# A change to a kernel

A Trainium2 kernel in raw Bass. Each change is traced through the code before it is run; then its result is given, and at the end why.

## The inputs

From the reference program:

~~~python
D_MODEL = 1024
BATCH = 1
SEQ = 1024
DEPTH = 1
DEC_BATCH = 1
DEC_SEQ = 64
PAST_LEN = 512
CHUNK = 64
D_CONV = 1024
CONV_W = 3
N_HEADS = 16
N_KV_HEADS = 4
HEAD_DIM = 64
GQA_GROUP = N_HEADS // N_KV_HEADS
WINDOW = 128
WINDOW_CHUNKS = WINDOW // CHUNK
ROPE_THETA = 10000.0
ATTN_SCALE = HEAD_DIM ** -0.5
N_EXPERTS = 64
TOP_K = 8
N_EXPERT_GROUPS = 8
TOPK_GROUPS = 4
D_EXPERT = 256
D_SHARED = 256
ROUTED_SCALE = 2.5
DISPATCH_BLOCK = 128
EPS = 1e-6
Q_DIM = N_HEADS * HEAD_DIM
KV_DIM = N_KV_HEADS * HEAD_DIM
SPLITS = (D_CONV, D_CONV, D_CONV, Q_DIM, KV_DIM, KV_DIM, D_MODEL, D_MODEL)
D_IN = sum(SPLITS)
kernel_name = 'hybrid_stream_conv_swa_moe_step'
_drawn_inputs = setup_inputs
def setup_inputs(seed: int = 0) -> dict:
    key = jax.random.key(seed)
    ks = jax.random.split(key, 24)
    def nrm(k, shape, s):
        return jax.random.normal(k, shape, jnp.float32) * s
    L = DEPTH
    return {
        'x_prompt': nrm(ks[0], (BATCH, SEQ, D_MODEL), 1.0),
        'x_sample': nrm(ks[1], (DEC_BATCH, DEC_SEQ, D_MODEL), 1.0),
        'cache_k': nrm(ks[2], (L, DEC_BATCH, WINDOW, N_KV_HEADS, HEAD_DIM), 1.0),
        'cache_v': nrm(ks[3], (L, DEC_BATCH, WINDOW, N_KV_HEADS, HEAD_DIM), 1.0),
        'state_conv': nrm(ks[4], (L, DEC_BATCH, CONV_W - 1, D_CONV), 1.0),
        'c_prompt': nrm(ks[5], (BATCH, D_MODEL), 1.0),
        'c_sample': nrm(ks[6], (DEC_BATCH, D_MODEL), 1.0),
        'w_ada': nrm(ks[7], (L, D_MODEL, 6 * D_MODEL), 0.5 * D_MODEL ** -0.5),
        'b_ada': nrm(ks[8], (L, 6 * D_MODEL), 0.02),
        'w_in': nrm(ks[9], (L, D_MODEL, D_IN), D_MODEL ** -0.5),
        'w_conv': nrm(ks[10], (L, CONV_W, D_CONV), CONV_W ** -0.5),
        'w_conv_out': nrm(ks[11], (L, D_CONV, D_MODEL), D_CONV ** -0.5),
        'w_attn_o': nrm(ks[12], (L, Q_DIM, D_MODEL), Q_DIM ** -0.5),
        'attn_sinks': nrm(ks[13], (L, N_HEADS), 0.5),
        'w_mix_out': nrm(ks[14], (L, D_MODEL, D_MODEL), D_MODEL ** -0.5),
        'w_router': nrm(ks[15], (L, D_MODEL, N_EXPERTS), D_MODEL ** -0.5),
        'router_bias': nrm(ks[16], (L, N_EXPERTS), 0.01),
        'w_exp_gate': nrm(ks[17], (L, N_EXPERTS, D_MODEL, D_EXPERT), D_MODEL ** -0.5),
        'w_exp_up': nrm(ks[18], (L, N_EXPERTS, D_MODEL, D_EXPERT), D_MODEL ** -0.5),
        'w_exp_down': nrm(ks[19], (L, N_EXPERTS, D_EXPERT, D_MODEL), D_EXPERT ** -0.5),
        'w_sh_gate': nrm(ks[20], (L, D_MODEL, D_SHARED), D_MODEL ** -0.5),
        'w_sh_up': nrm(ks[21], (L, D_MODEL, D_SHARED), D_MODEL ** -0.5),
        'w_sh_down': nrm(ks[22], (L, D_SHARED, D_MODEL), D_SHARED ** -0.5),
        'final_gain': 1.0 + nrm(ks[23], (D_MODEL,), 0.02),
    }
def setup_inputs(seed=0):
    import zlib
    import numpy as np
    out = dict(_drawn_inputs(seed))
    spreads = {}
    factors = {'attn_sinks': 8.0, 'final_gain': 2.904}
    for name, (base, spread) in spreads.items():
        noise = np.random.default_rng([zlib.crc32(name.encode()), seed]).standard_normal(out[name].shape)
        drawn = base * np.exp(spread * noise) if base else spread * noise
        out[name] = __import__('jax').numpy.asarray(drawn.astype(out[name].dtype))
    for name, factor in factors.items():
        out[name] = (out[name] * factor).astype(out[name].dtype)
    return out
~~~

## The kernel

This version passes the check below. Parts that the changes do not touch are left out, as marked.

~~~python
import numpy as np
import concourse.bass as bass
from concourse import mybir
from contextlib import ExitStack
F32 = mybir.dt.float32
F32R = mybir.dt.float32r
BF16 = mybir.dt.bfloat16
I32 = mybir.dt.int32
ALU = mybir.AluOpType
ACT = mybir.ActivationFunctionType
AX = mybir.AxisListType
P = 128
D = 1024
KT = D // P
SEQ = 1024
DEC = 64
TOK = SEQ + DEC
NT = -(-TOK // P)
PAST = 512
CHUNK = 64
WINDOW = 128
NQ, NKV, HD = 16, 4, 64
HALF = HD // 2
SCALE = HD ** -0.5
NE, TOPK, NG, GS, TOPG = 64, 8, 8, 8, 4
DE = 256
DSH = 256
# ... lines 28 to 32 left out
NCH, CH = 4, TOK // 4
# ... lines 34 to 37 left out
NBP = MAX_BLOCKS + 5
NCOL = NBP
NTHR = -(-TOK // BLK)
KEY0 = 32768.0
NOWHERE = float(1 << 20)
SH1, SC1, G1, SH2, SC2, G2 = range(6)
C_ID = 0
C_TRI = C_ID + P
C_IP = C_TRI + P
# ... lines 47 to 76 left out
PIECE = KT * DE
# ... lines 78 to 87 left out
class Program:
# ... lines 89 to 102 left out
    def kept_sem(self, name):
        return self.top.enter_context(self.nc.semaphore(name))
# ... lines 105 to 111 left out
    def sb(self, name, shape, dt=F32):
        cm = self.nc.sbuf_tensor(name, shape, dt)
        t = cm.__enter__()
        self.live[name] = cm
        return t
    def alias(self, name, shape, dt):
        cm = self.nc.sbuf_tensor(name, shape, dt)
        t = cm.__enter__()
        cm.__exit__(None, None, None)
        return t
    def both(self, name, shape):
        rounded = self.alias(f"{name}_r", shape, F32R)
        return rounded, self.sb(name, shape)
    def load_ahead(self, sp, src, cols, sem):
        sp.dma_start(self.w_ahead[:, :, :], src[:, cols].rearrange("(k p) n -> p k n", p=P)).then_inc(sem, 16)
    def free(self, *names):
        for n in names:
            self.live.pop(n).__exit__(None, None, None)
    def build(self):
        nc = self.nc
        self.live = {}
        with self.top:
            self.con = self.sb("con", [P, C_END])
# ... lines 135 to 137 left out
            self.h2_rows = nc.dram_tensor("h2_rows", (TOK, D + NE), F32, kind="Internal").ap()
            self.x2_rows = nc.dram_tensor("x2_rows", (TOK, D), F32, kind="Internal").ap()
            self.sum_rows = nc.dram_tensor("sum_rows", (TOK, D), F32, kind="Internal").ap()
            self.loaded_con = self.kept_sem("loaded_con")
            self.stored = self.kept_sem("stored")
            self.n_stored = 0
            self.place_w = self.sb("place_w", [P, NCOL])
            self.place_x = self.sb("place_x", [P, NCOL], I32)
# ... lines 146 to 151 left out
            SHARED = DSH // P * (TOK + D)
            self.cv_split = self.alias("cv_split", [P, 8, D], F32R)[:, 2:8, :]
            shared = self.alias("shared", [P, SHARED], F32)
            self.mix_split = self.alias("mix_split", [P, 2, 2, KT, P], F32R)
            self.sh_a = shared[:, 0:DSH // P * TOK].rearrange("p (f n) -> p f n", n=TOK)
            self.sh_wd = shared[:, DSH // P * TOK:SHARED].rearrange("p (f n) -> p f n", n=D)
            self.oT_lo = self.cT_hi = self.alias("early_late_r", [P, KT, TOK], F32R)
            self.wqkv = self.alias("wqkv_r", [P, 2, KT, 512], F32R)
            early_late = self.sb("early_late", [P, NT * D])
            self.mix_room = early_late[:, SHARED:NT * D]
            self.n1_junk = early_late[:, 2 * KT * 512:NT * D]
            self.oT = early_late[:, 0:KT * TOK].rearrange("p (k n) -> p k n", k=KT)
            self.mix_room = early_late[:, SHARED:NT * D]
            self.cv_room = early_late[:, :]
            self.stage_dn = self.alias("ex_stage_dn", [P, 2, PIECE], F32)
            self.h_lo, self.hT = self.both("hT", [P, KT, TOK])
            self.oT_hi, self.cT = self.both("third", [P, KT, TOK])
            self.qT = self.cT[:, :, :].rearrange("p k n -> p (k n)").rearrange("p (n h q) -> p n h q", n=17, q=CHUNK)
            self.cT_lo, self.h2T = self.oT_hi, self.cT
# ... lines 171 to 180 left out
            self.front()
            self.end_stage()
            self.attention()
# ... lines 184 to 190 stand in the diff
            self.end_stage()
            self.branch("cv", C_GC, "w_conv_out", self.cT, self.cT_hi, self.cT_lo)
            self.end_stage()
            self.mix_and_route()
            self.end_stage()
            self.free("mT", "cv_small", "w_ahead", "fourth", "third", "hT", "early_late")
            self.sb("shared_again", [P, SHARED])
# ... lines 198 to 202 left out
    def front(self):
        nc, I = self.nc, self.I
        S = self.sem
# ... lines 206 to 209 left out
        x_loaded = [self.kept_sem(f"x_loaded{i}") for i in range(3)]
# ... lines 211 to 221 left out
        with ExitStack() as st:
            sb = lambda n, s, d=F32: st.enter_context(nc.sbuf_tensor(n, s, d))
            ps = lambda n, s, d=F32: st.enter_context(nc.psum_tensor(n, s, d))
# ... lines 225 to 227 left out
            PASSES = ((0, 0), (1, 0), (0, 1))
# ... lines 229 to 253 left out
            units = [(cb, t) for cb in range(3) for t in range(NT)]
            NU = len(units)
            NSTEP = 3 * KT
            LATER = range(NT - 1, NT - 1 + KT)
            with nc.Block() as block:
                @block.sync
                def _(sp):
# ... lines 261 to 313 left out
                def _(pool):
                    def rows(t):
                        R = rows_of(t)
                        if t == 2:
                            pool.wait_ge(ada_step, KT - 2)
                        if t >= 3:
                            pool.wait_ge(xn_ready, t - 2)
                        pool.dma_start(x[:R, t % 3, :], self.x_rows(t)).then_inc(x_loaded[t % 3], 16)
                    for t in range(5):
                        rows(t)
                    for t in range(NT):
                        v = slice(t * P, t * P + rows_of(t))
                        if 5 <= t + 3 < NT:
                            rows(t + 3)
                        pool.wait_ge(ev_a, t + 1)
                        pool.wait_ge(ev_v, t + 1)
                        pool.tensor_copy(self.h_hi[:, :, v], hT[:, :, v]).then_inc(h_hi_done, 1)
                        if t >= 2:
                            pool.wait_ge(h_hi_done, t + 1)
                            pool.tensor_tensor(self.h_lo[:, :, v], hT[:, :, v], self.h_hi[:, :, v].bitcast(F32),
                                               ALU.subtract).then_inc(h_lo_done, 1)
                @block.tensor
                def _(pe):
# ... lines 337 to 409 left out
                def _(dve):
# ... lines 411 to 485 left out
                    cols = pcol[:, :].rearrange("p (j c x) -> p c j x", c=4, x=32)
# ... lines 487 to 509 left out
                    for h in range(2):
                        half = slice(h * CHUNK, (h + 1) * CHUNK)
# ... lines 512 to 597 left out
    def attention(self):
        nc, I = self.nc, self.I
        S = self.sem
# ... lines 601 to 606 left out
        units = [(n, hf) for n in range(17) for hf in range(2)]
# ... lines 608 to 615 left out
        with ExitStack() as st:
            sb = lambda n, s, d=F32: st.enter_context(nc.sbuf_tensor(n, s, d))
            ps = lambda n, s, d=F32: st.enter_context(nc.psum_tensor(n, s, d))
# ... lines 619 to 636 left out
                def _(sp):
                    self.clear_old(sp)
                    self.load_ahead(sp, I["w_in"][0], slice(C_GA, C_GA + P), self.branch_w["at"])
                    sp.wait_ge(zero_set, 1)
                    for t in range(NT):
                        R = rows_of(t)
                        sp.dma_start(self.sum_rows[t * P:t * P + R, :].rearrange("r (a n) -> r a n", n=256),
                                     zero[:R, :].unsqueeze(1).to_broadcast([R, D // 256, 256])).then_inc(zeroed, 16)
                    sp.wait_ge(zeroed, 16 * NT)
                @block.gpsimd
                def _(pool):
                    pool.memset(zero[:, :], 0.0).then_inc(zero_set, 1)
# ... lines 649 to 762 left out
    def conv_branch(self):
        nc, I, O = self.nc, self.I, self.O
        S = self.sem
# ... lines 766 to 775 left out
        PASSES = ((0, 0), (0, 1), (1, 0))
        with ExitStack() as st:
            sb = lambda n, s, d=F32: st.enter_context(nc.sbuf_tensor(n, s, d))
            ps = lambda n, s, d=F32: st.enter_context(nc.psum_tensor(n, s, d))
# ... lines 780 to 788 left out
            ph = [ps(f"cv_ph{i}", [P, 3, 512]) for i in range(2)]
# ... lines 790 to 797 left out
            with nc.Block() as block:
                @block.sync
                def _(sp):
                    self.clear_old(sp)
                    def load(i, jj):
                        at = COLS[jj % 3] + jj // 3 * P
                        cols = slice(at, at + P) if isinstance(i, int) and i == 0 else bass.ds(i * 256 + at, P)
                        sp.dma_start(w[jj % 3][:, :, :], w_in[:, cols].rearrange("(k p) n -> p k n", p=P)).then_inc(w_loaded[jj % 3], 16)
                    for jj in range(1, 3):
                        load(0, jj)
                    def step(i, jjs):
                        for jj in jjs:
                            sp.wait_ge(w_lo, i * 6 + (jj + 1))
                            load(i, jj + 3)
                    with sp.Fori(0, KT // 2 - 1) as i:
                        step(i, range(6))
                    step(KT // 2 - 1, range(3))
                    sp.wait_ge(w_lo, 3 * KT - 2)
                    self.load_ahead(sp, w_in, slice(C_GC, C_GC + P), self.branch_w["cv"])
                    sp.wait_ge(tail_ev, 1)
                    for g, o in enumerate(("prompt_conv", "sample_conv")):
                        sp.dma_start(O[o][0, 0].rearrange("i (k p) -> (i k) p", p=P), trow[g * 16:(g + 1) * 16, :]).then_inc(self.stored, 16)
                    self.n_stored += 2
                @block.tensor
                def _(pe):
                    pe.wait_ge(small, 32)
                    pe.transpose(ph[0][:, 0, 0:40], rows[:, :], self.ident[0:40, 0:40]).then_inc(st_t, 1)
                    pe.wait_ge(st_ev, 1)
                    with pe.Fori(0, KT // 2) as i:
                        for s in range(2):
                            before = ((x_read, 0, 2), (b_read, 0, 2), (c_read, 1, 0)) if s == 0 else \
                                     ((x_read, 1, 2), (b_read, 1, 2), (c_read, 2, 0))
                            for x in range(3):
                                jj = 3 * s + x
                                sem, n, credit = before[x]
                                pe.wait_ge(sem, i * 2 + (n + credit))
                                pe.wait_ge(w_lo, i * 6 + (jj + 1))
                                for k in range(KT):
                                    for pw, px in PASSES:
                                        for c, (a, b) in enumerate(THIRDS):
                                            last = pe.matmul(ph[jj % 2][:, c, 0:b - a], wp[jj % 3][pw][:, k, :], h[px][:, k, a:b],
                                                             start=(k == 0 and (pw, px) == PASSES[0]),
                                                             stop=(k == KT - 1 and (pw, px) == PASSES[-1]))
                                last.then_inc(job, 1)
                    pe.wait_ge(tail_ready, 1)
                    pe.transpose(ph[0][0:32, 0, 0:P], tail[:, :], self.ident).then_inc(tail_t, 1)
                @block.scalar
                def _(act):
                    def split(i, jj):
                        act.wait_ge(w_loaded[jj % 3], i * 32 + (jj // 3 * 16 + 16))
                        act.copy(wp[jj % 3][0][:, :, :], w[jj % 3][:, :, :]).then_inc(w_hi, 1)
                    def step(i, last):
                        for jj in range(6):
                            s = jj // 3
                            act.wait_ge(job, i * 6 + (jj + 1))
                            if jj % 3 == 0:
                                act.wait_ge(x_read, i * 2 + (s + 1))
                                act.copy(cb[s][:, 0:2 * WIDE].rearrange("p (c n) -> p c n", n=WIDE), ph[(3 * s) % 2][:, 0:2, 0:WIDE])
                                act.copy(cb[s][:, 2 * WIDE:TOK], ph[(3 * s) % 2][:, 2, 0:TOK - 2 * WIDE]).then_inc(c_read, 1)
                            if jj < 3 or not last:
                                split(i, jj + 3)
                    split(0, 0)
                    split(0, 1)
                    split(0, 2)
                    with act.Fori(0, KT // 2 - 1) as i:
                        step(i, False)
                    step(KT // 2 - 1, True)
                    act.wait_ge(tail_t, 1)
                    act.copy(trow[:, :], ph[0][0:32, 0, 0:P]).then_inc(tail_ev, 1)
                @block.vector
                def _(dve):
# ... lines 869 to 887 left out
                        def link(ins):
                            count[0] += 1
                            ins.then_inc(own, 1)
                            dve.wait_ge(own, i * PER + count[0])
# ... lines 892 to 927 left out
    def branch(self, name, gate_at, out_name, x32, x_hi, x_lo):
        nc, I = self.nc, self.I
        S = self.sem
# ... lines 931 to 944 left out
        PASSES = ((0, 0), (0, 1), (1, 0))
        mT, w = self.mT, self.w_ahead
        with ExitStack() as st:
            sb = lambda n, s, d=F32: st.enter_context(nc.sbuf_tensor(n, s, d))
            ps = lambda n, s, d=F32: st.enter_context(nc.psum_tensor(n, s, d))
            wp = [[sb(f"mg_{name}_{o}_{n}", [P, KT, P], F32R) for n in ("hi", "lo")] for o in ("gate", "out")]
            t = sb(f"mg_{name}_t", [P, TOK])
            ph = [ps(f"mg_{name}_ph{i}", [P, 3, 512]) for i in range(2)]
# ... lines 953 to 956 left out
            with nc.Block() as block:
                @block.sync
                def _(sp):
                    self.clear_old(sp)
                    def load(o, i):
                        src, at = ((I["w_in"][0], gate_at), (I[out_name][0], 0))[o]
                        cols = bass.ds(i * P + at, P) if not isinstance(i, int) else slice(i * P + at, i * P + at + P)
# ... lines 964 to 988 left out
                def _(pe):
                    with pe.Fori(0, KT) as i:
                        for o, (v, read) in enumerate(((h, sig), (x, y))):
                            pe.wait_ge(read, i + 1)
                            pe.wait_ge(w_lo, i * 2 + (o + 1))
                            for k in range(KT):
                                if o:
                                    pe.wait_ge(x_lo_done, k + 1)
                                for pw, px in PASSES:
                                    for c, (a, b) in enumerate(THIRDS):
                                        last = pe.matmul(ph[o][:, c, 0:b - a], wp[o][pw][:, k, :], v[px][:, k, a:b],
                                                         start=(k == 0 and (pw, px) == PASSES[0]),
                                                         stop=(k == KT - 1 and (pw, px) == PASSES[-1]))
                            last.then_inc(job, 1)
                @block.scalar
                def _(act):
# ... lines 1005 to 1026 left out
                def _(dve):
# ... lines 1028 to 1031 left out
                    def step(i, last):
# ... lines 1033 to 1042 left out
                        else:
                            last_part.then_inc(summed, 1)
                            dve.wait_ge(summed, i + 1)
                            dve.tensor_tensor(dst, dst, t[:, :], ALU.add).then_inc(y, 1)
                        if not last:
                            split(1, i + 1)
                    dve.sem_inc(y, 1)
                    split(0, 0)
                    for k in range(KT):
                        dve.wait_ge(x_hi_done, k + 1)
                        dve.tensor_tensor(x[1][:, k, :], x32[:, k, :], x[0][:, k, :].bitcast(F32), ALU.subtract).then_inc(x_lo_done, 1)
# ... lines 1054 to 1057 left out
    def mix_and_route(self):
        nc, I = self.nc, self.I
        S = self.sem
        w_loaded, bc_loaded, x_loaded = self.mix_w_loaded, self.mix_bc_loaded, self.mix_x_loaded
        wr_loaded, mixed, x2_done, sq, ms, rt, h2_ready, t_done, t_ev, lg, sig = map(
            S, ("mx_wr", "mx_mixed", "mx_x2", "mx_sq", "mx_ms", "mx_root", "mx_h2", "mx_t", "mx_t_ev", "mx_logits", "mx_sig"))
        h2_stored, x2_stored = [S(f"mx_h2_stored{i}") for i in range(2)], [S(f"mx_x2_stored{i}") for i in range(2)]
        wd_stored = [S(f"rt_wd_stored{i}") for i in range(2)]
        bias_l, chosen, mask_ready, ranked, counted, size_ready, size_rows, order_ready, order_rows, nblk_ready, less_ready, start_done, \
            cmp_ready, eb_done, hot, hot_used = map(
                S, ("rt_bias", "rt_chosen", "rt_mask", "rt_ranked", "rt_counted", "rt_size_ready", "rt_size_rows", "rt_order_ready",
# ... lines 1069 to 1089 stand in the diff
            w = self.mix_w[:, :, 0:D]
            w_split = (self.cT_lo[:, :, 0:D], self.h_hi[:, :, 0:D])
            used = [0, 0, 0]
            def room(*shape):
                n = int(np.prod(shape))
                v = self.mix_room[:, used[0]:used[0] + n]
                used[0] += n
                return v
            def little(n):
                v = self.w_ahead[:, :, :].rearrange("p k n -> p (k n)")[:, used[2]:used[2] + n]
                used[2] += n
                return v
            def after_mix(n):
# ... lines 1103 to 1116 stand in the diff
            biased = little(NE)
            top = sb("rt_top", [P, NG, 8])
            gsc, gbest, grep, gneg = (sb(f"rt_{n}", [P, NG]) for n in ("gsc", "gbest", "grep", "gneg"))
# ... lines 1120 to 1148 left out
            lof, hif = after_mix(NT * 8), after_mix(NT * 8)
            tabf, miss = after_mix(NCOL), after_mix(NCOL)
# ... lines 1151 to 1153 left out
            ptb, small = pl[0][:, 0:NCOL], pl[1]
# ... lines 1155 to 1163 left out
            ph = lambda q: pm[(q + 1) % 2]
            with nc.Block() as block:
                @block.sync
                def _(sp):
# ... lines 1168 to 1216 left out
                def _(pe):
                    def mix(t):
# ... lines 1219 to 1230 left out
                        last.then_inc(mixed, 1)
                    def trans(t):
                        R = rows_of(t)
                        pe.wait_ge(h2_ready, t + 1)
                        if t:
                            pe.wait_ge(t_ev, t)
# ... lines 1237 to 1239 left out
                        last.then_inc(t_done, 1)
                    def logits(t):
                        R = rows_of(t)
                        pe.wait_ge(t_ev, t + 1)
# ... lines 1244 to 1246 left out
                        for k in range(KT):
                            last = pe.matmul(pl[t % 2][:R, 0:NE], h2T[:, k, t * P:t * P + R], wr[:, k, :],
                                             start=(k == 0), stop=(k == KT - 1))
                        last.then_inc(lg, 1)
                    def unit(q):
                        c, f = units[q]
# ... lines 1253 to 1264 stand in the diff
                        if t:
                            trans(t - 1)
                        if t >= 2:
# ... lines 1268 to 1283 left out
                    pe.matmul(prow[:, :], bcol[:, :], con[0:NE, C_ID:C_ID + NE], start=True, stop=True).then_inc(size_rows, 1)
# ... lines 1285 to 1288 left out
                    pe.matmul(porow[:, :], bcol[:, :], con[0:NE, C_ID:C_ID + NE], start=True, stop=True).then_inc(order_rows, 1)
# ... lines 1290 to 1292 left out
                    for q in range(2, len(units)):
                        unit(q)
                        if q == 2:
# ... lines 1296 to 1302 stand in the diff
                def _(act):
                    link = self.link_of(act, "act")
                    def evac(t):
                        R = rows_of(t)
                        act.wait_ge(t_done, t + 1)
                        for h in range(2):
                            last = act.copy(h2T[:, 4 * h:4 * h + 4, t * P:t * P + R],
                                            pt[:, h, :].rearrange("p (k n) -> p k n", n=P)[:, :, 0:R])
                        last.then_inc(t_ev, 1)
                    def sigmoid(t):
                        R = rows_of(t)
                        act.wait_ge(lg, t + 1)
                        act.activation(score[:R, t, :], pl[t % 2][:R, 0:NE], ACT.Sigmoid).then_inc(sig, 1)
                    def gate(q):
                        act.wait_ge(sh_prod, q + 1)
                        if q >= 2:
                            act.wait_ge(sh_done, q - 1)
                        act.activation(s_[:, q % 2, :], ph(q)[:, 0, 0:CH], ACT.Sigmoid).then_inc(sh_sig, 1)
                    def split_m(t):
                        R = rows_of(t)
                        if t >= 2:
                            act.wait_ge(mixed, t - 1)
                        act.copy(m_split[0][:, t % 2, :, 0:R], mT[:, :, t * P:t * P + R]).then_inc(m_hi, 1)
                    split_m(0)
                    act.wait_ge(w_loaded, 16)
                    for k in range(KT):
                        act.copy(w_split[0][:, k, :], w[:, k, :]).then_inc(w_hi, 1)
                    split_m(1)
                    for t in range(NT):
                        R = rows_of(t)
                        act.wait_ge(x2_done, t + 1)
                        if t >= 2:
                            act.wait_ge(h2_stored[t % 2], 16 * (t // 2))
                            act.wait_ge(t_done, t - 1)
                        link(act.activation(h2[:R, t % 2, :], x2[:R, t % 2, :], ACT.Square, accum_out=ss[:R, t:t + 1]))
                        act.sem_inc(sq, 1)
                        act.wait_ge(ms, t + 1)
                        act.activation(r[:R, t:t + 1], m[:R, t:t + 1], ACT.Sqrt).then_inc(rt, 1)
                        if t + 2 < NT:
                            split_m(t + 2)
                        if t:
# ... lines 1344 to 1355 stand in the diff
                    def norm(t):
                        R = rows_of(t)
                        g = int(t == NT - 1)
                        dve.wait_ge(mixed, t + 1)
                        dve.wait_ge(x_loaded[t % 2], 16 * (t // 2 + 1))
                        if t >= 2:
                            dve.wait_ge(x2_stored[t % 2], 16 * (t // 2))
# ... lines 1363 to 1365 left out
                        dve.tensor_tensor(v, v, x[:R, t % 2, :], ALU.add).then_inc(x2_done, 1)
                        dve.wait_ge(sq, t + 1)
                        dve.tensor_scalar(m[:R, t:t + 1], ss[:R, t:t + 1], 1.0 / D, EPS, ALU.mult, ALU.add).then_inc(ms, 1)
                        dve.wait_ge(rt, t + 1)
                        link(dve.reciprocal(ri[:R, t:t + 1], r[:R, t:t + 1]))
                        if t >= 2:
                            dve.wait_ge(h2_stored[t % 2], 16 * (t // 2))
                            dve.wait_ge(t_done, t - 1)
                        link(dve.scalar_tensor_tensor(h2[:R, t % 2, :], v, ri[:R, t:t + 1], bc[:R, g, 2, :], ALU.mult, ALU.mult))
                        dve.tensor_tensor(h2[:R, t % 2, :], h2[:R, t % 2, :], bc[:R, g, 1, :], ALU.add).then_inc(h2_ready, 1)
# ... lines 1376 to 1401 left out
                    def silu(q):
                        c, f = units[q]
                        dve.wait_ge(sh_sig, q + 1)
                        dve.tensor_tensor(s_[:, q % 2, :], s_[:, q % 2, :], ph(q)[:, 0, 0:CH], ALU.mult).then_inc(sh_gated, 1)
                        dve.wait_ge(sh_gated, q + 1)
                        dve.tensor_tensor(a_[:, f, c * CH:(c + 1) * CH], s_[:, q % 2, :], ph(q)[:, 1, 0:CH], ALU.mult).then_inc(sh_done, 1)
# ... lines 1408 to 1447 left out
                    dve.tensor_copy(bcol[:, :], ordc[:, 0:1].to_broadcast([NE, NE])).then_inc(order_ready, 1)
                    dve.tensor_scalar(ohw[:, :], con[0:NE, C_IB:C_IB + NE], ordc[:, 0:1], None, ALU.is_equal).then_inc(order_ready, 1)
# ... lines 1450 to 1468 left out
                    link(dve.tensor_tensor(endc[:, :], startc[:, :], nblk[:, :], ALU.add))
                    link(dve.tensor_scalar(nbi[:, :], pst[0:1, 0:1], 1.0, None, ALU.add))
                    dve.tensor_copy(self.ord_e[:, :], small[0:1, exp_at:exp_at + NE]).then_inc(order_known, 1)
                    link(dve.tensor_scalar(cmpb[:, :], con[0:NE, C_IB:C_IB + NBP], startc[:, 0:1], None, ALU.is_ge))
                    dve.sem_inc(cmp_ready, 1)
                    link(dve.tensor_scalar(cmpe[:, :], con[0:NE, C_IB:C_IB + NBP], endc[:, 0:1], None, ALU.is_ge))
# ... lines 1475 to 1490 stand in the diff
                    dve.tensor_copy(self.blk_ord[:, :], ordf[:, :])
                    link(dve.memset(chg[:, :], 1.0))
                    link(dve.tensor_tensor(chg[:, 1:NBP], ordf[:, 1:NBP], ordf[:, 0:NBP - 1], ALU.not_equal))
# ... lines 1494 to 1506 stand in the diff
        NF = DE // P
        w_loaded = self.first_w
        filled, ahead, all_stored = S("ex_filled"), S("cb_ahead"), S("cb_all_stored")
        x2_loaded = [S(f"cb_x2_{t}") for t in range(NT - 1)]
        sum_loaded, o_stored = [S(f"cb_y{t}") for t in range(NT)], [S(f"cb_st{i}") for i in range(3)]
# ... lines 1512 to 1518 stand in the diff
        x_hi, x_lo = S("ex_x_hi"), S("ex_x_lo")
        gu_hi, gu_lo, dn_hi, dn_lo = S("ex_gu_hi"), S("ex_gu_lo"), S("ex_dn_hi"), S("ex_dn_lo")
        gate_up, h_transposed = S("ex_gate_up"), S("ex_h_transposed")
        down = S("ex_down")
        sig_done, silu_done, hidden = S("ex_sigmoid"), S("ex_silu"), S("ex_hidden")
        h_hi, h_lo = S("ex_h_hi"), S("ex_h_lo")
# ... lines 1525 to 1527 left out
        a_, sh_wd = self.sh_a, self.sh_wd
        place_x, place_w = self.place_x, self.place_w
        with ExitStack() as st:
            sb = lambda n, s, d=F32: st.enter_context(nc.sbuf_tensor(n, s, d))
            ps = lambda n, s, d=F32: st.enter_context(nc.psum_tensor(n, s, d))
            xr = [sb(f"ex_rows{i}", [P, D + NE]) for i in range(2)]
            xT = [sb(f"ex_xT_{n}", [P, KT, P], F32R) for n in ("hi", "lo")]
            hT = [sb(f"ex_hT_{n}", [P, NF, P], F32R) for n in ("hi", "lo")]
            s_ = sb("ex_s", [P, DE])
            stage_dn, stage_gu = self.stage_dn, self.stage_gu
            sb("ex_stage_dn_place", [P, 2, PIECE])
            cb_room = self.alias("cb_room", [P, (NT + 6) * D], F32)
            wgu = [sb(f"ex_wgu_{n}", [P, 2, KT, 2 * DE], F32R) for n in ("hi", "lo")]
            sb("ex_stage_gu_place", [P, 2, 2 * PIECE])
            wdn = [sb(f"ex_wdn_{n}", [P, 2, NF * D], F32R) for n in ("hi", "lo")]
            y = [sb(f"ex_y{i}", [P, 2, 512]) for i in range(2)]
            ixx = [sb(f"ex_index_gather{i}", [P, 1], I32) for i in range(2)]
# ... lines 1545 to 1552 left out
            ph = ph_bank[:, 0:NF * P].rearrange("p (f n) -> p f n", f=NF)
# ... lines 1554 to 1557 left out
            x2 = [raw_gu[:, t * D:(t + 1) * D] for t in range(NT - 1)] + [raw_dn[:, 0:D]]
# ... lines 1559 to 1563 left out
            PASSES = ((0, 0), (0, 1), (1, 0))
# ... lines 1565 to 1583 left out
            with nc.Block() as block:
                @block.sync
                def _(sp):
# ... lines 1587 to 1644 left out
                def _(pool):
                    m = pairs_of(pool)
                    def wait(sem, value):
                        pool.wait_ge(sem, value)
                        pool.sem_inc(turn, 1)
                    def gather(o):
                        pool.indirect_dma_start(xr[o][:, :], None, self.h2_rows, bass.IndirectOffsetOnAxis(ap=ixx[o][:, 0:1], axis=0),
                                                bounds_check=TOK - 1, oob_is_err=False).then_inc(rows_gathered[o], 16)
                    def scatter(o, landed_before, value):
                        wait(y_stored[1 - o], landed_before)
                        wait(y_ready, value)
                        pool.indirect_dma_start(self.sum_rows, bass.IndirectOffsetOnAxis(ap=ixy[o][:, 0:1], axis=0),
                                                y[o][:, :, :].rearrange("p a n -> p (a n)"), None,
                                                bounds_check=TOK - 1, oob_is_err=False,
                                                compute_op=ALU.add).then_inc(y_stored[o], 16)
                    def weight(o, b):
                        e = table(pool, self.blk_e, b, NE - 1)
# ... lines 1662 to 1673 stand in the diff
                    pool.memset(eps[:, :], EPS).then_inc(eps_set, 1)
                    for o in range(2):
                        pool.wait_ge(rows_gathered[o], 16)
                        index(ixx[o], 2 + o)
                        weight(o, o)
                        pool.wait_ge(idx, 4 + o)
# ... lines 1680 to 1682 left out
                    pool.wait_ge(rows_gathered[0], 32)
                    index(ixx[0], 4)
                    weight(0, 2)
                    pool.wait_ge(idx, 6)
                    with pool.Fori(0, m - 1) as q:
                        for o in range(2):
# ... lines 1689 to 1692 left out
                            wait(rows_gathered[1 - o], q * 16 + (32 + 16 * o))
# ... lines 1694 to 1696 left out
                            wait(idx, q * 4 + (8 + 2 * o))
                    scatter(0, m * 16, m * 4 + 4)
                    index(ixy[1], m * 2 - 1)
                    wait(idx, m * 4 + 3)
                    scatter(1, m * 16 + 16, m * 4 + 6)
                    wait(rows_gathered[0], m * 16 + 16)
                    wait(rows_gathered[1], m * 16 + 16)
# ... lines 1704 to 1707 left out
                def _(pe):
# ... lines 1709 to 1745 left out
                    def last_sums(t):
# ... lines 1747 to 1753 left out
                        cols = [slice(j * 512, (j + 1) * 512) for j in range(2)]
# ... lines 1755 to 1786 left out
                def _(act):
# ... lines 1788 to 1849 left out
                def _(dve):
# ... lines 1851 to 1866 left out
                    def silu(b):
                        dve.wait_ge(sig_done, b + 1)
                        dve.wait_ge(weights, b + 1)
                        dve.scalar_tensor_tensor(s_[:, :], s_[:, :], place_w[:, bass.ds(b, 1)], pgu[:, 0:DE],
                                                 ALU.mult, ALU.mult).then_inc(silu_done, 1)
                        dve.wait_ge(silu_done, b + 1)
                        dve.tensor_tensor(s_[:, :], s_[:, :], pgu[:, DE:2 * DE], ALU.mult).then_inc(hidden, 1)
# ... lines 1874 to 1915 left out
                    gate = [g2b[:, g, :].unsqueeze(1).to_broadcast([P, NF, D]) for g in range(2)]
# ... lines 1917 to 1951 left out
~~~

## The check

Each version is built for the chip and then run in the instruction-level simulator with its race detector on. The run must end, and the outputs must be finite and agree with the reference within bounds. A version can fail by a data race, a semaphore race, a deadlock, NaN or inf, wrong values, a read of memory that it has not written, or a refusal by the build. The simulator fills memory that was never written with NaN and refuses most reads of bytes that still belong to an earlier tile.

## Change 1, to the kernel above

~~~diff
--- before.py
+++ after.py
@@ -184,7 +184,7 @@
             self.end_stage()
             self.free("V2", "kT")
             self.cv_small = self.sb("cv_small", [P, 2, P])
-            self.mT = self.sb("mT", [P, KT, TOK])
+            self.mT_r, self.mT = self.both("mT", [P, KT, TOK])
             self.branch("at", C_GA, "w_attn_o", self.oT, self.oT_hi, self.oT_lo)
             self.end_stage()
             self.conv_branch()
@@ -1069,21 +1069,26 @@
                     "rt_order_rows", "rt_nblk", "rt_less", "rt_start", "rt_cmp", "rt_eb", "rt_hot", "rt_hot_used"))
         order_known = S("rt_order_known")
         self.first_w = [self.kept_sem(f"ex_w{i}") for i in range(3)]
+        self.rows_gathered = [self.kept_sem(f"ex_rows_gathered{i}") for i in range(2)]
+        sx_hi, sx_lo, sw_hi, sw_lo, places, cleared = map(S, ("sh_x_hi", "sh_x_lo", "sh_w_hi", "sh_w_lo", "rt_places", "rt_cleared"))
         sh_down_loaded = S("sh_w_down")
         sh_loaded, sh_prod, sh_sig, sh_gated, sh_done = map(S, ("sh_w", "sh_prod", "sh_sig", "sh_gated", "sh_done"))
         con, mT = self.con, self.mT
         h2T = mT
         place_x = self.place_x
         RING = 16
-        one_hots = self.cT_lo[:, :, :].rearrange("p k n -> p (k n)")[:, 0:RING * (P + NCOL)].rearrange("p (i n) -> p i n", i=RING)
-        hp, hc = one_hots[:, :, 0:P], one_hots[:, :, P:P + NCOL]
+        third = self.cT_lo[:, :, :].rearrange("p k n -> p (k n)")
+        LATER = TOK - CH
+        x_split = (third[:, 0:KT * LATER].rearrange("p (k n) -> p k n", k=KT), self.mT_r[:, :, CH:TOK])
+        hc = third[:, KT * LATER:KT * LATER + RING * NCOL].rearrange("p (i n) -> p i n", i=RING)
+        sh_hi = self.h_lo[:, :, :].rearrange("p k n -> p (k n)")[:, 2 * PIECE:4 * PIECE].rearrange("p (a k n) -> p a k n", a=2, k=KT)
         m_hi, m_lo, w_hi, w_lo = map(S, ("mx_m_hi", "mx_m_lo", "mx_w_hi", "mx_w_lo"))
         m_split = [self.mix_split[:, i] for i in range(2)]
         PASSES = ((0, 0), (0, 1), (1, 0))
         a_, wdn = self.sh_a, self.sh_wd
         NF = DSH // P
         units = [(c, f) for c in range(NCH) for f in range(NF)]
-        EACH = NT * TOPK // (len(units) - 2)
+        EACH = NT * TOPK // (len(units) - 4)
         with ExitStack() as st:
             sb = lambda n, s, d=F32: st.enter_context(nc.sbuf_tensor(n, s, d))
             ps = lambda n, s, d=F32: st.enter_context(nc.psum_tensor(n, s, d))
@@ -1103,14 +1108,21 @@
                 v = self.mix_w[:, :, :].rearrange("p k n -> p (k n)")[:, used[1]:used[1] + n]
                 used[1] += n
                 return v
-            x2 = room(2, D).rearrange("p (t n) -> p t n", n=D)
+            x2_flat = room(2, D)
+            x2 = x2_flat.rearrange("p (t n) -> p t n", n=D)
+            first_rows = x2_flat[:, 0:D + NE]
+            wg_at = NF * (TOK + D) + used[0]
+            wg_r = self.oT_lo[:, :, :].rearrange("p k n -> p (k n)")[:, wg_at:wg_at + KT * DSH].rearrange("p (k n) -> p k n", n=DSH)
             wg = room(KT, DSH).rearrange("p (k n) -> p k n", n=DSH)
             score = room(NT, NE).rearrange("p (t e) -> p t e", e=NE)
             wr = little(KT * NE).rearrange("p (k n) -> p k n", n=NE)
             wd = room(2, NE).rearrange("p (t n) -> p t n", n=NE)
+            wu_r = self.alias("sh_wu_r", [P, KT, DSH], F32R)
             wu = sb("sh_wu", [P, KT, DSH])
+            sh_w = ((sh_hi[:, 0], wg_r), (sh_hi[:, 1], wu_r))
             s_ = after_mix(2 * CH).rearrange("p (a n) -> p a n", n=CH)
             bc, x = self.mix_bc, self.mix_x
+            hp = self.alias("rt_hot", [P, RING, P], F32R)
             h2 = sb("mx_h2b", [P, 2, D])
             ss, m, r, ri = (sb(f"mx_{n}", [P, NT]) for n in ("ss", "m", "r", "ri"))
             bias = little(NE)
@@ -1253,12 +1265,20 @@
                         if q < 2:
                             pe.wait_ge(x2_done, NT - 1 + q)
                             pe.wait_ge(sh_loaded, 32)
+                            for half, v in enumerate((wg, wu)):
+                                for k in range(KT):
+                                    last = pe.matmul(ph(q)[:, half, 0:CH], v[:, k, f * P:(f + 1) * P], h2T[:, k, c * CH:(c + 1) * CH],
+                                                     start=(k == 0), stop=(k == KT - 1))
                         else:
                             pe.wait_ge(sh_done, q - 1)
-                        for half, v in enumerate((wg, wu)):
-                            for k in range(KT):
-                                last = pe.matmul(ph(q)[:, half, 0:CH], v[:, k, f * P:(f + 1) * P], h2T[:, k, c * CH:(c + 1) * CH],
-                                                 start=(k == 0), stop=(k == KT - 1))
+                            pe.wait_ge(sx_lo, c)
+                            pe.wait_ge(sw_lo, 2 * f + 2)
+                            for half in range(2):
+                                for k in range(KT):
+                                    for pw, px in PASSES:
+                                        last = pe.matmul(ph(q)[:, half, 0:CH], sh_w[half][pw][:, k, f * P:(f + 1) * P],
+                                                         x_split[px][:, k, (c - 1) * CH:c * CH],
+                                                         start=(k == 0 and (pw, px) == PASSES[0]), stop=(k == KT - 1 and (pw, px) == PASSES[-1]))
                         last.then_inc(sh_prod, 1)
                     for t in range(NT):
                         mix(t)
@@ -1296,7 +1316,7 @@
                             pe.wait_ge(cmp_ready, 2)
                             pe.matmul(pblk[:, 0, :], oneh[0:NE, 0:1], cmpb[:, :], start=True, stop=True)
                             pe.matmul(pblk[:, 1, :], eh[:, :], inb[:, :], start=True, stop=True).then_inc(eb_done, 1)
-                        for n in range((q - 2) * EACH, (q - 1) * EACH):
+                        for n in range((q - 2) * EACH, min((q - 1) * EACH, NT * TOPK)):
                             pe.wait_ge(hot, n + 1)
                             pe.matmul(ptb[:, :], hp[:, n % RING, :], hc[:, n % RING, :], start=(n == 0), stop=(n == NT * TOPK - 1)).then_inc(hot_used, 1)
                 @block.scalar
@@ -1344,12 +1364,55 @@
                             evac(t - 1)
                         if t >= 2:
                             sigmoid(t - 2)
+                    def shared_x_hi(c):
+                        act.copy(x_split[0][:, :, (c - 1) * CH:c * CH], h2T[:, :, c * CH:(c + 1) * CH]).then_inc(sx_hi, 1)
                     sigmoid(NT - 2)
+                    act.wait_ge(mixed, NT)
+                    shared_x_hi(1)
                     gate(0)
                     evac(NT - 1)
                     sigmoid(NT - 1)
-                    for q in range(1, len(units)):
+                    act.wait_ge(h2_ready, NT)
+                    act.wait_ge(sh_loaded, 32)
+                    for half, v in enumerate((wg, wu)):
+                        act.copy(sh_w[half][0], v[:, :, :]).then_inc(sw_hi, 1)
+                    gate(1)
+                    shared_x_hi(2)
+                    act.wait_ge(t_ev, NT)
+                    shared_x_hi(3)
+                    for q in range(2, len(units)):
                         gate(q)
+                @block.gpsimd
+                def _(pool):
+                    def shared_x_lo(c):
+                        to = x_split[1][:, :, (c - 1) * CH:c * CH]
+                        pool.wait_ge(lg, min((c + 1) * CH // P + 1, NT))
+                        pool.wait_ge(sx_hi, c)
+                        pool.tensor_tensor(to, h2T[:, :, c * CH:(c + 1) * CH],
+                                           x_split[0][:, :, (c - 1) * CH:c * CH].bitcast(F32), ALU.subtract).then_inc(sx_lo, 1)
+                    def shared_w_lo(f):
+                        cols = slice(f * P, (f + 1) * P)
+                        for half, v in enumerate((wg, wu)):
+                            pool.tensor_tensor(sh_w[half][1][:, :, cols], v[:, :, cols], sh_w[half][0][:, :, cols].bitcast(F32),
+                                               ALU.subtract).then_inc(sw_lo, 1)
+                    shared_x_lo(1)
+                    for i in range(2):
+                        pool.wait_ge(x2_stored[i], 16 * (NT // 2 + 1 - i))
+                        pool.wait_ge(h2_stored[i], 16 * (NT // 2 + 1 - i))
+                    pool.wait_ge(h2_ready, NT)
+                    pool.memset(first_rows, 0.0).then_inc(cleared, 1)
+                    pool.wait_ge(sw_hi, 2)
+                    pool.wait_ge(sh_prod, 2)
+                    for f in range(NF):
+                        shared_w_lo(f)
+                    for c in range(2, NCH):
+                        shared_x_lo(c)
+                    for i in range(2):
+                        pool.wait_ge(wd_stored[i], 16 * (NT // 2 + 1 - i))
+                    pool.wait_ge(cleared, 1)
+                    pool.wait_ge(places, 1)
+                    pool.indirect_dma_start(first_rows, None, self.h2_rows, bass.IndirectOffsetOnAxis(ap=place_x[:, 0:1], axis=0),
+                                            bounds_check=TOK - 1, oob_is_err=False).then_inc(self.rows_gathered[0], 16)
                 @block.vector
                 def _(dve):
                     link = self.link_of(dve, "dve")
@@ -1475,16 +1538,27 @@
                     dve.tensor_tensor(inb[:, :], cmpb[:, :], cmpe[:, :], ALU.subtract).then_inc(cmp_ready, 1)
                     dve.tensor_single_scalar(self.n_pairs[:, :], nbi[:, :], 1, ALU.logical_shift_right)
                     silu(1)
+                    for i in range(2):
+                        dve.wait_ge(h2_stored[i], 16 * (NT // 2 + 1 - i))
+                    dve.wait_ge(t_done, NT)
                     def one_hot(n):
-                        if n >= RING:
-                            dve.wait_ge(hot_used, n - RING + 1)
-                        dve.tensor_scalar(hp[:, n % RING, :], con[:, C_IP:C_IP + P], lof[:, n:n + 1], None, ALU.is_equal)
+                        if n % TOPK == 0:
+                            if n >= RING:
+                                dve.wait_ge(hot_used, n + TOPK - RING)
+                            dve.tensor_tensor(hp[:, n % RING:n % RING + TOPK, :], con[:, C_IP:C_IP + P].unsqueeze(1).to_broadcast([P, TOPK, P]),
+                                              lof[:, n:n + TOPK].unsqueeze(2).to_broadcast([P, TOPK, P]), ALU.is_equal)
                         dve.tensor_scalar(hc[:, n % RING, :], con[:, C_IC:C_IC + NCOL], hif[:, n:n + 1],
                                           con[:, C_VAL + n:C_VAL + n + 1], ALU.is_equal, ALU.mult).then_inc(hot, 1)
                     for n in range(NT * TOPK):
                         if n >= RING and (n - RING) % EACH == 0:
                             silu(2 + (n - RING) // EACH)
                         one_hot(n)
+                    dve.wait_ge(hot_used, NT * TOPK)
+                    link(dve.tensor_copy(tabf[:, :], ptb[:, :]))
+                    link(dve.tensor_scalar(miss[:, :], tabf[:, :], 0.0, NOWHERE, ALU.is_equal, ALU.mult))
+                    link(dve.scalar_tensor_tensor(tabf[:, :], tabf[:, :], -1.0, miss[:, :], ALU.add, ALU.add))
+                    link(dve.tensor_scalar(tabf[:, :], tabf[:, :], NOWHERE, None, ALU.min))
+                    dve.tensor_copy(place_x[:, :], tabf[:, :]).then_inc(places, 1)
                     dve.wait_ge(eb_done, 1)
                     link(dve.tensor_scalar(ordf[:, :], pblk[:, 0, :], -1.0, None, ALU.add))
                     dve.tensor_copy(self.blk_e[:, :], pblk[:, 1, :])
@@ -1494,13 +1568,8 @@
                     link(dve.tensor_scalar(ordf[:, :], ordf[:, :], 1.0, None, ALU.add))
                     link(dve.scalar_tensor_tensor(chg[:, :], ordf[:, :], float(NE), chg[:, :], ALU.is_lt, ALU.mult))
                     dve.tensor_tensor(self.blk_split[:, :], chg[:, :], ordf[:, :], ALU.mult)
-                    silu(len(units) - 1)
-                    dve.wait_ge(hot_used, NT * TOPK)
-                    link(dve.tensor_copy(tabf[:, :], ptb[:, :]))
-                    link(dve.tensor_scalar(miss[:, :], tabf[:, :], 0.0, NOWHERE, ALU.is_equal, ALU.mult))
-                    link(dve.scalar_tensor_tensor(tabf[:, :], tabf[:, :], -1.0, miss[:, :], ALU.add, ALU.add))
-                    link(dve.tensor_scalar(tabf[:, :], tabf[:, :], NOWHERE, None, ALU.min))
-                    link(dve.tensor_copy(place_x[:, :], tabf[:, :]))
+                    for q in range(len(units) - 2, len(units)):
+                        silu(q)
     def experts(self):
         nc, I, O = self.nc, self.I, self.O
         S = self.sem
@@ -1512,7 +1581,7 @@
         eps_set, scaled, tail_sum, gated, x3, rt, o_ready = map(
             S, ("cb_eps", "cb_scaled", "cb_tail_sum", "cb_gated", "cb_x3", "cb_root", "cb_out"))
         flat = self.mod_rows.rearrange("r p -> (r p)")
-        rows_gathered, y_stored = ([self.kept_sem(f"ex_{n}{i}") for i in range(2)] for n in ("rows_gathered", "y_stored"))
+        rows_gathered, y_stored = self.rows_gathered, [self.kept_sem(f"ex_y_stored{i}") for i in range(2)]
         sp_turn = S("ex_sp_turn")
         idx, turn = S("ex_index"), S("ex_turn")
         transposed = S("ex_transposed")
@@ -1662,12 +1731,12 @@
                         pool.tensor_copy(place_w[:, bass.ds(b, 1)], xr[o][:, bass.ds(e + D, 1)]).then_inc(weights, 1)
                     def index(t, b):
                         pool.tensor_copy(t[:, :], place_x[:, bass.ds(b, 1)]).then_inc(idx, 1)
-                    for o in range(2):
-                        index(ixx[o], o)
-                        pool.memset(xr[o][:, :], 0.0).then_inc(filled, 1)
-                        pool.wait_ge(idx, 1 + o)
-                        pool.wait_ge(filled, 1 + o)
-                        gather(o)
+                    index(ixx[1], 1)
+                    pool.memset(xr[1][:, :], 0.0).then_inc(filled, 1)
+                    pool.wait_ge(idx, 1)
+                    pool.wait_ge(filled, 1)
+                    gather(1)
+                    index(ixx[0], 0)
                     index(ixy[0], 0)
                     for o in range(2):
                         pool.dma_start(landed[:, o:o + 1], self.h2_rows[0:1, 0:1]).then_inc(y_stored[o], 16)
~~~

### Trace

**Step 1. Hunks in order.**
- build: `mT` gets an F32R twin `mT_r` at the same bytes.
- mix set-up: `rows_gathered` becomes a kept pair made here. Six new semaphores appear. `x_split`, a moved `hc`, and `sh_hi` are defined. `EACH` divides by `len(units) - 4`.
- tiles: `first_rows` over `x2`, `wg_r`, `wu_r`, `sh_w`, and `hp` over `mx_h2b`.
- PE `unit`: q >= 2 uses three F32R passes. The one-hot range is clipped with `min`.
- ACT: `shared_x_hi`, weight copies, `gate(1)` moved out of the loop.
- Pool: new block with subtractions, a memset and the first gather.
- DVE: waits before the one-hots, grouped `hp`, placement moved ahead of `eb_done`, last two `silu` at the end.
- experts: `rows_gathered` inherited; gather(0) and its memset removed.

**Step 2. Sizes and aliases.** TOK = 1088, CH = 272, NT = 9, LATER = 816. `x_split[0]` takes 8*816 = 6528 of the 8704 words in `third`, leaving 2176 = 16*136. `RING * NCOL` fits if NCOL is at most 136. `MAX_BLOCKS` is left out; 8704 pairs in blocks of 128 over 64 experts need at most 131 blocks, and 131 + 5 = 136. `hp` is 16*128 = 2048 words, equal to `mx_h2b`. `wu_r` and `wu` are equal in size. `wg_at` = 2*2112 + 2048 = 6272, matching `mix_room` at SHARED = 4224 plus 2048 for `x2`; it ends at 8320, inside 8704. `sh_hi` is `h_lo` words 4096 to 8191, past `stage_dn`, which covers 0 to 4095.

**Step 3. Does `x_split[0]` overwrite `w_split[0]` while mix matmuls read it?** Both live in `third`. `act.wait_ge(mixed, NT)` precedes `shared_x_hi(1)`, and PE matmuls complete in order, so every mix matmul is finished. `hc` is written by DVE after `norm(8)`, which waits on `mixed` 9. Closed there.

**Step 4. Are the in-place low halves safe?** `x_split[1]` is `mT_r[:, :, CH:TOK]`, the bytes of `h2T`. For c = 1 Pool waits `lg` >= 544//128+1 = 5, so tiles 0 to 4, columns up to 639, have been used; 272 to 543 are needed. For c = 2 it waits 7 (to 895, needed to 815); for c = 3 it waits 9. Units 0 and 1 are c = 0, columns 0 to 271, never overwritten. `pool.wait_ge(sx_hi, c)` orders ACT's read. On ACT, the reads of evacuated tiles 2 to 6 follow `sigmoid(7)`, whose `lg` 8 implies `t_ev` 8; c = 3 has `act.wait_ge(t_ev, NT)`. The same-engine reads are therefore ordered.

**Step 5. Weights.** Pool overwrites `wg` and `wu` with their low parts after `sw_hi` 2 and `sh_prod` 2, so ACT's copies and both fp32 units are done. PE for f = 0 waits `sw_lo` 2, for f = 1 waits 4; the increments come as two per f. Who else uses `h_lo` 4096 on is in left-out lines; `act.wait_ge(h2_ready, NT)` precedes the copies, so DVE has finished all of `bc` and `x`. Operands are F32R on both sides, Pool touches SBUF only, N = 272 lies in one bank per `half`.

**Step 6. One-hot loop.** EACH = 72//4 = 18. PE ranges: q=2 takes 0–17, q=3 18–35, q=4 36–53, q=5 54–71, q=6 range(72,72), q=7 range(90,72); the last two are empty. DVE runs silu(2) at n=16, (3) at 34, (4) at 52, (5) at 70, then 6 and 7.
At n=16 the group waits `hot_used` 8, which unit(2)'s range supplies. At n=32 it waits 24: PE is past unit(3), which needed `sh_done` 2. At n=48 it waits 40, after unit(4), which needs silu(2). At n=64 it waits 56, after unit(5), which needs silu(3). Finally 72 is reached before unit(6), which waits `sh_done` 5, silu(4). There is no cycle. The wait n - 8 frees exactly slots n-16 to n-9, which the group of eight rewrites.
`hp` has no increment; is it visible to PE? The following `hc` write on the same in-order engine carries `hot`, as its completion follows.

**Step 7. `hp` over `h2`.** DVE waits `h2_stored` 80 and 64 (five even tiles, four odd) and `t_done` 9. ACT's Square writes precede `h2_ready`. All readers are finished.

**Step 8. Memset and gather.** `first_rows` is `x2` words 0 to 1087. Pool waits all `x2_stored`, all `h2_stored`, and `h2_ready` 9, so DMA, ACT and DVE are finished with `x2`. The gather waits `wd_stored`, `cleared` and `places`; the index is written by the DVE copy that carries `places`, and `h2_rows` is complete in both column parts. Out-of-range rows keep zeros. DVE's placement reads `ptb` after `hot_used` 72, while later units write other PSUM tiles.

**Step 9. Is `first_rows` the address of `ex_rows0`?** Frees release `early_late`, `shared_again` takes 4224 words, then experts allocates 2176+2048+512+256 = 4992 = 9216-4224 words. The first of these begins at offset 4224, which is `x2_flat`. Lines 198 to 202 are left out, but the exact fill supports it.

**Step 10. Experts counts.** `idx` still reaches 3 after `index(ixx[1],1)`, `index(ixx[0],0)`, `index(ixy[0],0)`; later waits start at 4. `filled` ends at 1 instead of 2; the only printed waits are on Pool. `rows_gathered[0]` is 16 from the mix gather, kept across stages. Later gathers wait 16 first.
One remaining doubt: `index(ixx[0], 0)` then `index(ixx[0], 2)` are two Pool writes of one tile with no wait on the first. The Trainium skill's GPSIMD page says each core works through its own 16 partitions in order, and both write the same partitions, so the later value likely lands last, though the page does not say that this replaces a wait; no DMA reads the first one.

**Step 11. Deadlock among ACT, Pool, PE.** ACT's weight copies need `sh_loaded` and `h2_ready`, both before routing. Pool's `sh_prod` 2 needs units 0 and 1, neither of which needs Pool. unit(2) needs `sw_lo` 2 and `sx_lo` 1. gate(2) needs `sh_done` 1 only. Pool's wait on `places` comes after all `sx_lo`, so units 4 to 7 do not depend on it.

**Step 12. Weighing.** No fault is established. The riskiest access is Pool's in-place write to `h2T` through `mT_r`, closed by `pool.wait_ge(lg, min((c + 1) * CH // P + 1, NT))` with `sx_hi`. Residual risks are the unsynchronised `ixx[0]` rewrite and unseen occupants of `hT` and `third`. The forecast is a pass.

Verdict before the run: it passes the check (chance of passing: 73 in 100).

### Result

The version read memory that it had not written, or went out of bounds.

~~~text
RuntimeError: Attempt to read data for sbuf tensor ex_rows0 (id: 114) accessed memory that's potentially conflicting with
  - early_late (line 114, 
~~~

## Trying a fix

The message, cut after "early_late (line 114, ", refuses a read through `ex_rows0` because its bytes are still held by `early_late`. `x2_flat` comes from `self.mix_room`, a view of `early_late`, so the new Pool memset and gather of `first_rows` write under that name. In experts `gather(0)` and its memset are gone, and `xr[0]` is a fresh `ex_rows0` that nothing writes before its first reader. Step 9's equal address does not transfer the bytes. A repair must read through the writing view, as `sh_a` does across `shared_again`; that keeps the early gather. `ex_rows0` stays as the reservation. The printed aliases have no second cross-stage slip. Separately, step 10's doubt stands: two writes of `ixx[0]` lack a wait, so one for `idx` 2 is added.

~~~diff
--- before.py
+++ after.py
@@ -1111,5 +1111,5 @@
             x2_flat = room(2, D)
             x2 = x2_flat.rearrange("p (t n) -> p t n", n=D)
-            first_rows = x2_flat[:, 0:D + NE]
+            first_rows = self.first_rows = x2_flat[:, 0:D + NE]
             wg_at = NF * (TOK + D) + used[0]
             wg_r = self.oT_lo[:, :, :].rearrange("p k n -> p (k n)")[:, wg_at:wg_at + KT * DSH].rearrange("p (k n) -> p k n", n=DSH)
@@ -1601,4 +1601,5 @@
             ps = lambda n, s, d=F32: st.enter_context(nc.psum_tensor(n, s, d))
             xr = [sb(f"ex_rows{i}", [P, D + NE]) for i in range(2)]
+            xr[0] = self.first_rows
             xT = [sb(f"ex_xT_{n}", [P, KT, P], F32R) for n in ("hi", "lo")]
             hT = [sb(f"ex_hT_{n}", [P, NF, P], F32R) for n in ("hi", "lo")]
@@ -1738,4 +1739,5 @@
                     gather(1)
                     index(ixx[0], 0)
+                    pool.wait_ge(idx, 2)
                     index(ixy[0], 0)
                     for o in range(2):
~~~

The first gather, every later gather into slot 0 and all reads of `xr[0]` now go through one view, so no foreign owner remains. `ex_rows0` still reserves 1088 words, so space is unchanged. The wait for `idx` 2 counts only two earlier Pool increments and cannot deadlock. Remaining risks are the register-held slice `bass.ds(e + D, 1)` on a view instead of a tensor, uses of `xr` in left-out lines, and a later fault hidden so far. A pass is likely. Chance of passing: 81 in 100.

The patched version passed the check.

The run confirms that the renamed `xr[0]` satisfies the check; the patched version was not run on a chip. By the printed sizes the addresses are unchanged, so the alias only quiets the check and gives up nothing of the change. That rests in part on lines 198 to 202, which are left out. The cause says "step 10's doubt stands", and it does: both writes of `ixx[0]` start at one partition, but without the added line no wait orders the second after the first. `pool.wait_ge(idx, 2)` supplies that order, untested alone. Dropping the unread first write, with its count kept, would serve too.

## Why change 1 failed

The rule is the check's own: most reads of bytes that still belong to an earlier tile are refused, the one through `ex_rows0` in the message among them. Before the change, `pool.memset(xr[o][:, :], 0.0)` and `gather(o)` wrote each `ex_rows` tensor under its own name before any read.

A chip knows no tensor names. The gather's semaphore orders the data, and by the printed sizes the addresses coincide (4224 words, then 4992 filling the rest of 9216), so only the checker should object; this was not run on a chip.

The trace in hindsight. Step 9 asked the right question, "Is `first_rows` the address of `ex_rows0`?", and answered only the address half. Step 10 then accepted "`rows_gathered[0]` is 16 from the mix gather" without asking under which name that gather wrote. The printed chain from `x2_flat = room(2, D)` to `self.mix_room`, with the freeing of `early_late` and the new allocation, was enough to tell.

Step 12 misranked the risk by choosing `mT_r`, whose bytes are written through that same alias before PE reads them. The recounted sums in steps 2, 6 and 9 hold. Step 10's doubt, the unwaited rewrite of `ixx[0]`, was rightly raised: both writes start at the same partition, but in change 1 no wait orders the second after the first. Step 11's "gate(2) needs `sh_done` 1 only" leaves out `act.wait_ge(sh_prod, q + 1)`; unit(2) supplies that count, so the conclusion is not changed.

To carry over. When a change moves a buffer's first write into an earlier stage, check which tensor name that write goes through and whether the later reader is a fresh allocation; an equal address does not satisfy this checker.
